# Start-up input casts and the early casts for later chunks in block 0 of a two-layer hybrid trunk kernel

A Trainium2 kernel in raw Bass for eight cores, reviewed for correctness before it was run.

## The reference

~~~python
import jax, jax.numpy as jnp
from jax import lax
import numpy as np
D_MODEL = 1024
BATCH = 8
SEQ = 8192
DEPTH = 2
DEC_BATCH = 32
DEC_SEQ = 64
PAST_LEN = 4096
CHUNK = 64
MLP_CHUNK = 128
HEAD_DIM = 64
D_A = 512
N_HEADS_A = D_A // HEAD_DIM
D_B = 256
POOL_WINDOWS = (2, 4, 8, 16)
N_POOL_GROUPS = len(POOL_WINDOWS)
POOL_GROUP_DIM = D_B // N_POOL_GROUPS
POOL_STATE = max(POOL_WINDOWS) - 1
D_C = 256
N_HEADS_C = D_C // HEAD_DIM
CONV_W = 3
D_MIX = D_A + D_B + D_C
D_IN = 2 * D_A + D_B + 3 * D_C
D_FF = -(-8 * D_MODEL // (3 * 256)) * 256
ALPHA = (2 * DEPTH) ** 0.25
BETA = (8 * DEPTH) ** -0.25
LN_EPS = 1e-5
kernel_name = 'hybrid_stream_gmlp_pool_shortconv_step'
def layer_norm(x, g, b):
    xf = x.astype(jnp.float32)
    mu = jnp.mean(xf, axis=-1, keepdims=True)
    var = jnp.mean(jnp.square(xf - mu), axis=-1, keepdims=True)
    return ((xf - mu) * lax.rsqrt(var + LN_EPS) * g.astype(jnp.float32) + b.astype(jnp.float32)).astype(x.dtype)
def chunk_mlp(u, v, w_spatial, b_spatial):
    bsz, s, _ = v.shape
    pad = (-s) % MLP_CHUNK
    vp = jnp.pad(v, ((0, 0), (0, pad), (0, 0)))
    n = (s + pad) // MLP_CHUNK
    vb = vp.reshape(bsz, n, MLP_CHUNK, N_HEADS_A, HEAD_DIM)
    blk = jnp.arange(MLP_CHUNK) // CHUNK
    mask = blk[None, :] <= blk[:, None]
    ws = jnp.where(mask[None], w_spatial, jnp.zeros((), w_spatial.dtype))
    z = jnp.einsum('hij,bnjhd->bnihd', ws, vb) + b_spatial.T[None, None, :, :, None]
    z = z.reshape(bsz, n * MLP_CHUNK, D_A)[:, :s]
    return u * z
def pool_mixer(xb, pool_prefix, pos0, w_pool, pool_scale):
    bsz, s, _ = xb.shape
    padded = jnp.concatenate([pool_prefix.astype(xb.dtype), xb], axis=1)
    cs = jnp.cumsum(padded.astype(jnp.float32), axis=1)
    cs = jnp.pad(cs, ((0, 0), (1, 0), (0, 0)))
    pos = pos0 + jnp.arange(s)
    end = POOL_STATE + 1
    groups = []
    for g, w in enumerate(POOL_WINDOWS):
        c0 = g * POOL_GROUP_DIM
        c1 = c0 + POOL_GROUP_DIM
        win = cs[:, end:end + s, c0:c1] - cs[:, end - w:end - w + s, c0:c1]
        cnt = jnp.minimum(pos + 1, w).astype(jnp.float32)[None, :, None]
        groups.append(win / cnt)
    pooled = jnp.stack(groups, axis=2)
    xg = xb.reshape(bsz, s, N_POOL_GROUPS, POOL_GROUP_DIM).astype(jnp.float32)
    diff = (pooled - xg).astype(xb.dtype)
    out = jnp.einsum('bsgc,gce->bsge', diff, w_pool).reshape(bsz, s, D_B) * pool_scale
    return out, padded[:, -POOL_STATE:]
def short_conv(gb, gc, h, conv_prefix, conv_w):
    s = h.shape[1]
    z = gc * h
    padded = jnp.concatenate([conv_prefix.astype(z.dtype), z], axis=1)
    y = conv_w[0] * padded[:, 0:s]
    for k in range(1, CONV_W):
        y = y + conv_w[k] * padded[:, k:k + s]
    return gb * y, padded[:, -(CONV_W - 1):]
def trunk_layer(x, pool_prefix, conv_prefix, pos0, ln_mix_g, ln_mix_b, w_in, v_norm_g, v_norm_b,
                w_spatial, b_spatial, w_pool, pool_scale, conv_w, w_out,
                ln_ffn_g, ln_ffn_b, w_gate, w_up, w_down):
    proj = jnp.einsum('bsd,de->bse', x, w_in)
    cuts = [D_A, 2 * D_A, 2 * D_A + D_B, 2 * D_A + D_B + D_C, 2 * D_A + D_B + 2 * D_C]
    u, v, xb, gb, gc, h = jnp.split(proj, cuts, axis=-1)
    v = layer_norm(v, v_norm_g, v_norm_b)
    out_a = chunk_mlp(u, v, w_spatial, b_spatial)
    out_b, pool_state = pool_mixer(xb, pool_prefix, pos0, w_pool, pool_scale)
    out_c, conv_state = short_conv(gb, gc, h, conv_prefix, conv_w)
    mix = jnp.einsum('bse,ed->bsd', jnp.concatenate([out_a, out_b, out_c], axis=-1), w_out)
    x = layer_norm(ALPHA * x + mix, ln_mix_g, ln_mix_b)
    hid = jax.nn.silu(jnp.einsum('bsd,df->bsf', x, w_gate)) * jnp.einsum('bsd,df->bsf', x, w_up)
    ffn = jnp.einsum('bsf,fd->bsd', hid, w_down)
    x = layer_norm(ALPHA * x + ffn, ln_ffn_g, ln_ffn_b)
    return x, pool_state, conv_state, v
def setup_inputs(seed: int = 0) -> dict:
    key = jax.random.key(seed)
    ks = jax.random.split(key, 24)
    f32 = jnp.float32
    nrm = lambda k, shp, sc: jax.random.normal(k, shp, f32) * sc
    return {
        'x_prompt': nrm(ks[0], (BATCH, SEQ, D_MODEL), 1.0),
        'x_sample': nrm(ks[1], (DEC_BATCH, DEC_SEQ, D_MODEL), 1.0),
        'state_pool': nrm(ks[2], (DEPTH, DEC_BATCH, POOL_STATE, D_B), 1.0),
        'state_conv': nrm(ks[3], (DEPTH, DEC_BATCH, CONV_W - 1, D_C), 1.0),
        'ln_mix_g': 1.0 + nrm(ks[4], (DEPTH, D_MODEL), 0.02),
        'ln_mix_b': nrm(ks[5], (DEPTH, D_MODEL), 0.02),
        'w_in': nrm(ks[6], (DEPTH, D_MODEL, D_IN), D_MODEL ** -0.5),
        'v_norm_g': 1.0 + nrm(ks[7], (DEPTH, D_A), 0.02),
        'v_norm_b': nrm(ks[8], (DEPTH, D_A), 0.02),
        'w_spatial': nrm(ks[9], (DEPTH, N_HEADS_A, MLP_CHUNK, MLP_CHUNK), MLP_CHUNK ** -0.5),
        'b_spatial': 1.0 + nrm(ks[10], (DEPTH, N_HEADS_A, MLP_CHUNK), 0.02),
        'w_pool': nrm(ks[11], (DEPTH, N_POOL_GROUPS, POOL_GROUP_DIM, POOL_GROUP_DIM), POOL_GROUP_DIM ** -0.5),
        'pool_scale': 1.0 + nrm(ks[12], (DEPTH, D_B), 0.1),
        'conv_w': nrm(ks[13], (DEPTH, CONV_W, D_C), CONV_W ** -0.5),
        'w_out': nrm(ks[14], (DEPTH, D_MIX, D_MODEL), BETA * D_MIX ** -0.5),
        'ln_ffn_g': 1.0 + nrm(ks[15], (DEPTH, D_MODEL), 0.02),
        'ln_ffn_b': nrm(ks[16], (DEPTH, D_MODEL), 0.02),
        'w_gate': nrm(ks[17], (DEPTH, D_MODEL, D_FF), D_MODEL ** -0.5),
        'w_up': nrm(ks[18], (DEPTH, D_MODEL, D_FF), D_MODEL ** -0.5),
        'w_down': nrm(ks[19], (DEPTH, D_FF, D_MODEL), BETA * D_FF ** -0.5),
    }
def reference(x_prompt, x_sample, state_pool, state_conv, ln_mix_g, ln_mix_b, w_in, v_norm_g, v_norm_b,
              w_spatial, b_spatial, w_pool, pool_scale, conv_w, w_out,
              ln_ffn_g, ln_ffn_b, w_gate, w_up, w_down):
    bp = x_prompt.shape[0]
    zero_pool = jnp.zeros((bp, POOL_STATE, D_B), x_prompt.dtype)
    zero_conv = jnp.zeros((bp, CONV_W - 1, D_C), x_prompt.dtype)
    yp, ys = x_prompt, x_sample
    pool_p, pool_s, conv_p, conv_s, v_s = [], [], [], [], []
    for l in range(DEPTH):
        params = (ln_mix_g[l], ln_mix_b[l], w_in[l], v_norm_g[l], v_norm_b[l],
                  w_spatial[l], b_spatial[l], w_pool[l], pool_scale[l], conv_w[l], w_out[l],
                  ln_ffn_g[l], ln_ffn_b[l], w_gate[l], w_up[l], w_down[l])
        yp, sp_pool, sp_conv, _ = trunk_layer(yp, zero_pool, zero_conv, 0, *params)
        ys, ss_pool, ss_conv, ss_v = trunk_layer(ys, state_pool[l], state_conv[l], PAST_LEN, *params)
        pool_p.append(sp_pool)
        conv_p.append(sp_conv)
        pool_s.append(ss_pool)
        conv_s.append(ss_conv)
        v_s.append(ss_v)
    new_pool_prompt = jnp.stack(pool_p, axis=0)
    new_pool_sample = jnp.stack(pool_s, axis=0)
    new_conv_prompt = jnp.stack(conv_p, axis=0)
    new_conv_sample = jnp.stack(conv_s, axis=0)
    new_chunk_v_sample = jnp.stack(v_s, axis=0)
    return (yp, ys, new_pool_prompt, new_pool_sample, new_conv_prompt, new_conv_sample, new_chunk_v_sample)
~~~

## The kernel before

This version passed the check below.

Parts that the change does not touch are left out, as marked.

~~~python
import contextlib
import math
import numpy as np
import concourse.bass as bass
import concourse.mybir as mybir
from concourse.bass_utils import run_bass_kernel_spmd
F32 = mybir.dt.float32
BF16 = mybir.dt.bfloat16
AF = mybir.ActivationFunctionType
ALU = mybir.AluOpType
D = 1024
DFF = 2816
NFC = 22
ALPHA = float(4 ** 0.25)
EPS = 1e-5
NSLOT = 14
NUNIT = 45
U_V, U_G, U_X, U_U, U_OUT0, U_GU0, U_DN0 = 0, 2, 4, 6, 8, 12, 34
N_CORES = 8
NCST = 66
class _Op:
    __slots__ = ("eng", "fn", "deps", "is_dma", "chan", "sig", "idx", "waits", "vc")
    def __init__(self, eng, fn, is_dma, chan):
        self.eng = eng
        self.fn = fn
# ... lines 26 to 30 left out
class Sched:
    ENGS = ("pe", "act", "dve", "pool", "sp")
    def __init__(self, nc):
# ... lines 34 to 37 left out
        self.n = 0
    def add(self, eng, fn, reads=(), writes=(), dma_chan=None):
        op = _Op(eng, fn, dma_chan is not None, dma_chan)
        op.idx = self.n
# ... lines 42 to 79 left out
    def _plan_waits(self):
        allops = sorted((op for e in self.ENGS for op in self.ops[e]), key=lambda o: o.idx)
        K = {e: {} for e in self.ENGS}
# ... lines 83 to 119 left out
    def emit(self, final_wait_eng="sp"):
# ... lines 121 to 134 left out
        with contextlib.ExitStack() as st:
            esem = {e: st.enter_context(nc.semaphore("s_" + e)) for e in self.ENGS}
            csem = {}
            for i, c in enumerate(chans):
                csem[c] = st.enter_context(nc.semaphore("c%d" % i))
# ... lines 140 to 144 left out
            def make(e):
                def body(eng):
                    for op in self.ops[e]:
                        todo = op.waits
                        for key, val in todo[:-1]:
                            eng.wait_ge(semof(key), val)
                        inst = op.fn(eng)
                        if todo:
# ... lines 153 to 155 left out
                        elif op.sig > 0:
                            inst.then_inc(esem[op.eng], 1)
                    if e == final_wait_eng:
                        for c in chans:
                            eng.wait_ge(csem[c], 16 * self.chan_count[c])
                return body
            for e in self.ENGS:
                if self.ops[e] or e == final_wait_eng:
                    engobj[e](make(e))
MAXC = 10
TW = MAXC * 128
# ... lines 167 to 177 left out
def build():
    nc = bass.Bass("TRN2", target_bir_lowering=False)
    NP = 8192
    def din(name, shape):
        return nc.dram_tensor(name, shape, F32, kind="ExternalInput").ap()
    def dout(name, shape):
        return nc.dram_tensor(name, shape, F32, kind="ExternalOutput").ap()
# ... lines 185 to 205 left out
    wbf = nc.dram_tensor("wbf", [2, NUNIT, 128, 2048], BF16).ap()
# ... lines 207 to 243 left out
    ps = nc.alloc_psum_tensor("ps", [128, 8, 512], F32)
# ... lines 245 to 258 left out
    SCK = [(0, 1056, [("xbuf", 0), ("xbuf", 1)]), (1056, 2112, [("pscr", 0), ("pscr", 1)]),
# ... lines 260 to 268 left out
    def hid_alias(f):
        if f < 8:
            return [("cat", f, s) for s in range(3)]
        if f < 12:
            lo, hi = (f - 8) * TW, (f - 7) * TW
            return [("vn", c) for c in range(MAXC) if c * 512 < hi and (c + 1) * 512 > lo]
        lo, hi = (f - 12) * TW // 2, (f - 11) * TW // 2
        out = []
        for a, b, ks in SCK:
            if a < hi and b > lo:
                out += ks
        return out
    HID_SCR = [("hid", f, s) for f in range(12, NFC) for s in range(3)]
    S = Sched(nc)
    st = {"pb": 0, "ld": 0, "io": 0, "t": 0.0, "xb": 0, "wb": False}
    later = []
    def after(us, fn, tag=None):
        later.append([st["t"] + us * 1000.0, fn, tag])
    def tick(tags=None, all_=False):
        i = 0
        while i < len(later):
            due, fn, tag = later[i]
            if all_ or due <= st["t"] or (tags is not None and tag in tags):
                later.pop(i)
                fn()
                i = 0
            else:
                i += 1
    def mm_time(n):
# ... lines 298 to 312 left out
    blocks = make_blocks()
    seq = [(bi, l, ui) for bi in range(len(blocks)) for l in range(2) for ui in range(NUNIT)]
    def emit_cast_load(n):
        _, l, ui = seq[n]
        s_ = n % NSLOT
        S.add("pool", lambda e: e.dma_start(out=ring[:, s_, :], in_=wun[l, ui]), writes=[("ring", s_)], dma_chan=("cv", s_))
    def emit_load(n):
        bi, l, ui = seq[n]
        if bi == 0:
            emit_cast_load(n)
            return
        s_ = n % NSLOT
        S.add("sp", lambda e: e.dma_start(out=ring[:, s_, :], in_=wbf[l, ui]),
              reads=[("wbf", l, ui)], writes=[("ring", s_)], dma_chan=("w", s_))
    kept = set()
    def use(n):
        assert n < st["ld"], (n, st["ld"])
        s_ = n % NSLOT
        bi, l, ui = seq[n]
        if bi == 0 and n not in kept and st["wb"]:
            kept.add(n)
            gate = [("cat", 3, 0)] if l == 0 and ui < U_OUT0 else []
            S.add("sp", lambda e: e.dma_start(out=wbf[l, ui], in_=ring[:, s_, :]),
                  reads=[("ring", s_)] + gate, writes=[("wbf", l, ui)], dma_chan=("wb", s_))
        return s_
# ... lines 338 to 343 left out
    def dram_rows(sub, c):
        src, dst = (xp, yp) if sub["kind"] == "p" else (xs, ys)
        r = sub["row"] + c * 128
        return src[r:r + 128, :], dst[r:r + 128, :]
    def chunks_of(bi):
        return [(sub, c, sub["c0"] + c) for sub in blocks[bi] for c in range(sub["nch"])]
    def load_xres(sub, c, cc, eng="pool"):
        src, _ = dram_rows(sub, c)
        S.add(eng, lambda e: e.dma_start(out=xres[:, cc, :], in_=src), writes=[("xres", cc)], dma_chan=("xl", cc, eng))
    held = {}
    def xslot(cc):
        s_ = st["xb"] % 4
        st["xb"] += 1
        if s_ in held:
            tick(tags=[("xT", held[s_])])
        held[s_] = cc
        return s_
    def transpose_chunk(cc, s_):
        b = alloc1()
        for k in range(8):
            S.add("pe", lambda e, k=k: e.transpose(out=psb(b)[:, k, :], in_=xbf[:, s_, k * 128:(k + 1) * 128], identity=idb[:]),
                  reads=[("xbf", s_), "idb"], writes=[PS(b)])
            mm_time(128)
        S.add("act", lambda e: e.copy(out=xT[:, :, cc * 128:(cc + 1) * 128], in_=psb(b)), reads=[PS(b)], writes=[("xT", cc)])
    def transpose_dma(cc, s_):
        S.add("sp", lambda e: e.dma_start_transpose(out=xT[:, :, cc * 128:(cc + 1) * 128], in_=xbf[:, s_, :]),
              reads=[("xbf", s_)], writes=[("xT", cc)], dma_chan=("xt", cc))
    fetch = {"list": [], "i": 0}
    def fetch_one():
        sub, c, cc = fetch["list"][fetch["i"]]
        fetch["i"] += 1
        s_ = xslot(cc)
        src, _ = dram_rows(sub, c)
        S.add("pool", lambda e: e.dma_start(out=xbf[:, s_, :], in_=src), writes=[("xbf", s_)], dma_chan=("xb", s_))
        return cc, s_
    def fetch_pend(cc, s_, us):
        def run():
            transpose_dma(cc, s_)
            if fetch["i"] < len(fetch["list"]):
                fetch_pend(*fetch_one(), 15.0)
        after(us, run, ("xT", cc))
    def need_xT(ccs):
        for cc in ccs:
            tick(tags=[("xT", cc)])
    def pdma(fn, reads=(), writes=()):
        ch = st["io"]
        st["io"] += 1
        return S.add("sp", fn, reads=list(reads), writes=list(writes), dma_chan=("pr", ch))
    pdma(lambda e: e.dma_start(out=idf[:], in_=ident), writes=["idf"])
    first = chunks_of(0)
    def cast_chunk(cc, lag):
        s_ = xslot(cc)
        S.add("act", lambda e: e.copy(out=xbf[:, s_, :], in_=xres[:, cc, :]), reads=[("xres", cc)], writes=[("xbf", s_)])
        after(lag, lambda: transpose_chunk(cc, s_), ("xT", cc))
    S.add("dve", lambda e: e.memset(mhalf, -0.5), writes=["mhalf"])
    S.add("act", lambda e: e.copy(out=idb[:], in_=idf[:]), reads=["idf"], writes=["idb"])
    load_xres(*first[0], eng="sp")
    cast_chunk(0, 0.0)
    for i in range(1, 4):
        after(1.75 * i - 0.3, lambda i=i: cast_chunk(i, 0.0), ("xT", i))
    brought = {0, 1, 2, 3}
    def bring(i, lag):
        if i not in brought:
            brought.add(i)
            cast_chunk(i, lag)
    for i in range(4, 10):
        after(1e9, lambda i=i: bring(i, 0.0), ("xT", i))
    S.add("dve", lambda e: e.memset(ptail, 0.0), writes=["ptail0", "ptail1"])
    S.add("dve", lambda e: e.memset(ctail, 0.0), writes=["ctail0", "ctail1"])
    def load_vn(l):
        S.add("sp", lambda e: e.dma_start(out=vng, in_=v_norm_g[l:l + 1, :].broadcast_to([128, 512])),
              writes=[("pscr", 0), ("pscr", 1)], dma_chan="pvg")
        S.add("sp", lambda e: e.dma_start(out=vnb, in_=v_norm_b[l:l + 1, :].broadcast_to([128, 512])),
              writes=[("pscr", 0), ("pscr", 1)], dma_chan="pvb")
    def load_ln(g, b, l, gate=[]):
        S.add("sp", lambda e: e.dma_start(out=lng[:], in_=g[l:l + 1, :].broadcast_to([128, D])),
              reads=gate, writes=["lng"], dma_chan="plg")
        S.add("sp", lambda e: e.dma_start(out=lnbt[:], in_=b[l:l + 1, :].broadcast_to([128, D])),
              reads=gate, writes=["lnbt"], dma_chan="plb")
    def load_states(l):
        S.add("sp", lambda e: e.dma_start(out=stin[0:60, 0, :], in_=spool[l]), writes=["stin"], dma_chan="si1")
        S.add("sp", lambda e: e.dma_start(out=stin[0:8, 1, :], in_=sconv[l]), writes=["stin2"], dma_chan="si2")
    stA = hid[:, 0:4096].bitcast(F32).rearrange("p (h j) -> p h j", j=128)
    onesb = hid[:, 8 * TW + 4096:8 * TW + 4160]
    stQ = xres[:, 8, :].rearrange("p (h j) -> p h j", j=64)
    stP = xres[:, 9, 0:512].rearrange("p (b j) -> p b j", j=128)
    KA = [("cat", j, s) for j in range(4) for s in range(3)]
    S.add("dve", lambda e: e.memset(onesb, 1.0), writes=["onesb"])
    pdma(lambda e: e.dma_start(out=cst_sb, in_=cst), writes=["cst"])
    def qdma(fn, writes):
        ch = st["io"]
        st["io"] += 1
        S.add("pool", fn, writes=writes, dma_chan=("pr", ch))
    emit_load(0)
    emit_load(1)
    for i in (1, 2, 3):
        load_xres(*first[i])
    for n in (2, 3, 4, 5):
        emit_load(n)
    load_xres(*first[4])
    load_xres(*first[5])
    qdma(lambda e: e.dma_start(out=stA, in_=wspT.rearrange("j l h i -> j (l h) i")), KA)
    qdma(lambda e: e.dma_start(out=bmat[:], in_=bsp), [("bmat", 0), ("bmat", 1)])
    for n in (6, 7):
        emit_load(n)
    load_xres(*first[6])
    load_xres(*first[7])
    qdma(lambda e: e.dma_start(out=stP, in_=wpb), [("xres", 9)])
    qdma(lambda e: e.dma_start(out=stQ[64:128, :, :], in_=wspQ.rearrange("j l h i -> j (l h) i")), [("xres", 8)])
    for n in (8, 9, 10, 11):
        emit_load(n)
    for n in range(12, NSLOT):
        emit_load(n)
    st["ld"] = NSLOT
    load_states(0)
    def setup_spatial():
        for l in range(2):
            s0, s1 = l * 16, l * 16 + 8
            S.add("act", lambda e, l=l, s0=s0: e.copy(out=wsT[:, s0:s0 + 8, :], in_=stA[:, l * 8:(l + 1) * 8, :]), reads=KA, writes=[("wsT", s0)])
            S.add("dve", lambda e, s0=s0: e.memset(wsT[64:128, s0:s0 + 8, 0:64], 0.0), writes=[("wsT", s0)])
            b3 = alloc1()
            for h in range(8):
                S.add("pe", lambda e, h=h, b3=b3, s0=s0: e.matmul(ps[(h % 2) * 64:(h % 2) * 64 + 64, b3, (h // 2) * 128:(h // 2 + 1) * 128],
                                                                 lhsT=onesb, rhs=wsT[:, s0 + h, :], start=True, stop=True),
                      reads=["onesb", ("wsT", s0)], writes=[PS(b3)])
            for j in range(4):
                S.add("dve", lambda e, l=l, j=j, b3=b3: e.scalar_tensor_tensor(
                    out=bmat[:, l * 4 + j, :], in0=ps[:, b3, j * 128:(j + 1) * 128], scalar=vbT[:, l, j:j + 1], in1=bmat[:, l * 4 + j, :],
                    op0=ALU.mult, op1=ALU.add),
                    reads=[PS(b3), "cst", ("bmat", l)], writes=[("bmat", l)])
    def setup_rest():
        for q in range(4):
            S.add("act", lambda e, q=q: e.activation(out=wpbd[:, q, :], in_=stP[:, q, :], func=AF.Copy, scale=pscale[:, q // 2, q % 2:q % 2 + 1]),
                  reads=[("xres", 9), "cst"], writes=["wpbd"])
        for l in range(2):
            s1 = l * 16 + 8
            S.add("dve", lambda e, s1=s1: e.memset(wsT[:, s1:s1 + 8, :], 0.0), writes=[("wsT", s1)])
            S.add("act", lambda e, l=l, s1=s1: e.copy(out=wsT[0:64, s1:s1 + 8, 0:64], in_=wsT[0:64, s1 - 8:s1, 0:64]),
                  reads=[("wsT", s1 - 8)], writes=[("wsT", s1)])
            S.add("act", lambda e, l=l, s1=s1: e.copy(out=wsT[64:128, s1:s1 + 8, 64:128], in_=stQ[64:128, l * 8:(l + 1) * 8, :]),
                  reads=[("xres", 8)], writes=[("wsT", s1)])
        S.add("dve", lambda e: e.memset(onesb[0:1, 0:1], 1.0), reads=["onesb"], writes=["onesb"] + [("vn", c) for c in range(8, MAXC)])
        load_xres(*first[8], eng="sp")
        load_xres(*first[9], eng="sp")
    def block_layer(bi, l, base):
        subs = blocks[bi]
        chs = chunks_of(bi)
        lastsub = subs[-1]
        final = (bi == len(blocks) - 1 and l == 1)
        nxt_l = 1 - l
        def R(n):
# ... lines 495 to 498 left out
        def v_apply(sub, c, banks):
            cc = sub["c0"] + c
            S.add("dve", lambda e: e.scalar_tensor_tensor(out=vnm[:, cc - 1:cc + 1], in0=vmv[:, cc - 1:cc + 1, 0], scalar=-1.0,
                                                          in1=vrs[:, cc - 1:cc + 1], op0=ALU.mult, op1=ALU.mult),
                  reads=[("vmv", cc - 1), ("vmv", cc), ("vrs", cc)], writes=[("vnm", cc)])
            for q in (c - 1, c):
                qq = sub["c0"] + q
                S.add("act", lambda e, qq=qq, b=banks[q]: e.activation(out=vn(qq), in_=ps[:, b, :], func=AF.Identity,
                                                                       scale=vrs[:, qq:qq + 1], bias=vnm[:, qq:qq + 1]),
                      reads=[PS(banks[q]), ("vrs", cc), ("vnm", cc)], writes=[("vn", qq)])
                if sub["kind"] == "s":
                    VG = [("pscr", 0), ("pscr", 1)]
                    S.add("dve", lambda e, q=q, qq=qq, b=banks[q]: e.scalar_tensor_tensor(
                        out=sscr[:, q % 2, :], in0=ps[:, b, :], scalar=vmv[:, qq, 0:1], in1=vng, op0=ALU.subtract, op1=ALU.mult),
                        reads=[("vmv", qq)] + VG, writes=[("sscr", q % 2), PS(banks[q])])
                    S.add("dve", lambda e, q=q, qq=qq: e.scalar_tensor_tensor(
                        out=vout[:, q, :], in0=sscr[:, q % 2, :], scalar=vrs[:, qq:qq + 1], in1=vnb, op0=ALU.mult, op1=ALU.add),
                        reads=[("sscr", q % 2), ("vrs", cc)] + VG, writes=["vout"])
        def v_stage(sub):
# ... lines 518 to 522 left out
            for c in range(sub["nch"]):
# ... lines 524 to 527 left out
                for kc in range(8):
                    w = (w0 if kc < 4 else w1)[:, kc % 4, :]
                    S.add("pe", lambda e, cc=cc, kc=kc, b=b, w=w: e.matmul(ps[:, b, :], lhsT=xT[:, kc, cc * 128:(cc + 1) * 128], rhs=w,
                                                                           start=(kc == 0), stop=(kc == 7)),
                          reads=[("xT", cc)] + RK(U_V + kc // 4), writes=[PS(b)])
                    mm_time(512)
                S.add("dve", lambda e, c=c, b=b: e.bn_stats(out=vst[:, c % 2, :], in_=ps[:, b, :]), reads=[PS(b)], writes=[("vst", c % 2)])
                S.add("dve", lambda e, c=c, cc=cc: e.bn_aggr(out=vmv[:, cc, :], in_=vst[:, c % 2, :]), reads=[("vst", c % 2)], writes=[("vmv", cc)])
                if c % 2 == 0:
                    if pend is not None:
# ... lines 538 to 547 left out
            if sample:
                S.add("sp", lambda e: e.dma_start(out=o_v[l].rearrange("(c p) d -> p c d", p=128), in_=vout),
                      reads=["vout"], dma_chan="ov")
            if sub is lastsub:
                done(base + U_V)
                done(base + U_V + 1)
        def f_stage(sub):
            sample = sub["kind"] == "s"
            nch, c0, si = sub["nch"], sub["c0"], sub["si"]
            T = nch * 128
            t0 = c0 * 128
            nseg, seglen = (4, 64) if sample else (1, 512)
            var = 1 if sample else 0
            LP, LC = nseg * (15 + seglen), nseg * (2 + seglen)
            xk = [("xT", c0 + c) for c in range(nch)]
            lastu = sub is lastsub
            def xb_seg(j):
# ... lines 565 to 583 left out
            if not sample:
                S.add("act", lambda e: e.copy(out=zbuf[:, :, 0:2], in_=ctail[:, l, :, :]), reads=["ctail%d" % l],
                      writes=[("zbuf", 0), ("zbuf", 1)] + (HID_SCR if sub["si"] == 0 else []))
                S.add("act", lambda e: e.copy(out=xbuf[:, :, 0:15], in_=ptail[:, l, :, :]), reads=["ptail%d" % l],
                      writes=[("xbuf", 0), ("xbuf", 1)])
            for j in range(2):
                b = fm_group(U_G, j)
                S.add("act", lambda e, j=j, b=b: e.copy(out=z_valid(j), in_=seg(ps[:, b, 0:T])), reads=[PS(b)], writes=[("zbuf", j)])
            if sample:
                for j in range(2):
                    b = alloc1()
                    S.add("pe", lambda e, j=j, b=b: e.matmul(ps[:, b, 0:60], lhsT=stin[0:60, 0, j * 128:(j + 1) * 128], rhs=idf[0:60, 0:60],
                                                             start=True, stop=True),
                          reads=["stin", "idf"], writes=[PS(b)])
                    S.add("act", lambda e, j=j, b=b: e.copy(out=xb_seg(j)[:, :, 0:15], in_=ps[:, b, 0:60].rearrange("p (s q) -> p s q", s=4)),
                          reads=[PS(b)], writes=[("xbuf", j)])
                    b = alloc1()
                    S.add("pe", lambda e, j=j, b=b: e.matmul(ps[:, b, 0:8], lhsT=stin[0:8, 1, j * 128:(j + 1) * 128], rhs=idf[0:8, 0:8],
                                                             start=True, stop=True),
                          reads=["stin2", "idf"], writes=[PS(b)])
                    S.add("act", lambda e, j=j, b=b: e.copy(out=z_seg(j)[:, :, 0:2], in_=ps[:, b, 0:8].rearrange("p (s q) -> p s q", s=4)),
                          reads=[PS(b)], writes=[("zbuf", j)])
                if l == 0:
# ... lines 607 to 609 left out
            A = pscr[:, 0, :]
            B = pscr[:, 1, :]
            AK, BK = ("pscr", 0), ("pscr", 1)
            def add(o, ok, a0, a1, ak):
                S.add("dve", lambda e: e.tensor_tensor(out=o, in0=a0, in1=a1, op=ALU.add), reads=ak, writes=[ok])
            def mac(o, ok, a0, sc, a1, rk):
                S.add("dve", lambda e: e.scalar_tensor_tensor(out=o, in0=a0, scalar=sc, in1=a1, op0=ALU.mult, op1=ALU.add), reads=rk, writes=[ok])
            def pool_diff(j):
                X, XK = xbuf[:, j, :], ("xbuf", j)
                Bv = B[:, 0:LP].rearrange("p (s q) -> p s q", s=nseg)[:, :, 15:]
                S.add("dve", lambda e: e.scalar_tensor_tensor(out=seg(cat(4 + j, t0, t0 + T)), in0=Bv, scalar=rw[:, j:j + 1],
                                                              in1=xb_valid(j), op0=ALU.mult, op1=ALU.subtract),
                      reads=[BK, XK, "cst"], writes=[("cat", 4 + j, si)])
                if sub["first"]:
                    rc = cst_sb[:, 4 + 15 * j:4 + 15 * (j + 1)]
                    S.add("dve", lambda e: e.tensor_tensor(out=A[:, 0:15], in0=B[:, 15:30], in1=rc, op=ALU.mult),
                          reads=[BK, "cst"], writes=[AK])
                    S.add("dve", lambda e: e.tensor_tensor(out=cat(4 + j, t0, t0 + 15), in0=A[:, 0:15], in1=X[:, 15:30], op=ALU.subtract),
                          reads=[AK, XK], writes=[("cat", 4 + j, si)])
            def pool0():
                X, XK = xbuf[:, 0, :], ("xbuf", 0)
# ... lines 631 to 633 left out
            def pool1a():
                X, XK = xbuf[:, 1, :], ("xbuf", 1)
# ... lines 636 to 641 left out
            CWK = ["cst"]
            def conv(j):
                ZK, YK = ("zbuf", j), ("ybuf", j)
# ... lines 645 to 647 left out
            for j in range(2):
                b = fm_group(U_G, 2 + j)
                S.add("dve", lambda e, j=j, b=b: e.tensor_tensor(out=z_valid(j), in0=z_valid(j), in1=seg(ps[:, b, 0:T]), op=ALU.mult),
                      reads=[PS(b), ("zbuf", j)], writes=[("zbuf", j)])
                S.add("act", lambda e, j=j: e.activation(out=seg(ybuf[:, j, 0:T]), in_=z_valid(j, 0), func=AF.Copy, scale=cw[:, l, j, 0:1]),
                      reads=[("zbuf", j)] + CWK, writes=[("ybuf", j)])
            if not sample:
                S.add("act", lambda e: e.copy(out=ctail[:, l, :, :], in_=zbuf[:, :, T:T + 2]), reads=[("zbuf", 0), ("zbuf", 1)],
                      writes=["ctail%d" % l])
            conv(0)
            conv(1)
            for j in range(2):
                b = fm_group(U_X, j)
                S.add("act", lambda e, j=j, b=b: e.copy(out=xb_valid(j), in_=seg(ps[:, b, 0:T])), reads=[PS(b)], writes=[("xbuf", j)])
            if not sample:
                S.add("act", lambda e: e.copy(out=ptail[:, l, :, :], in_=xbuf[:, :, T:T + 15]), reads=[("xbuf", 0), ("xbuf", 1)],
                      writes=["ptail%d" % l])
            pool0()
            for j in range(2):
                b = fm_group(U_X, 2 + j)
                S.add("dve", lambda e, j=j, b=b: e.tensor_tensor(out=cat(6 + j, t0, t0 + T), in0=ybuf[:, j, 0:T], in1=ps[:, b, 0:T], op=ALU.mult),
                      reads=[PS(b), ("ybuf", j)], writes=[("cat", 6 + j, si)])
            pool1a()
            if bi == 0 and l == 0 and sub["si"] == 0:
                setup_spatial()
            states = sample or sub["last"]
            m1, m2 = 15 * nseg, 2 * nseg
            if states:
                for j in range(2):
                    S.add("act", lambda e, j=j: e.copy(out=tl[:, j, 0:m1].rearrange("p (s q) -> p s q", s=nseg), in_=xb_seg(j)[:, :, seglen:seglen + 15]),
                          reads=[("xbuf", j)], writes=["tl"])
                    S.add("act", lambda e, j=j: e.copy(out=tl[:, j, 60:60 + m2].rearrange("p (s q) -> p s q", s=nseg), in_=z_seg(j)[:, :, seglen:seglen + 2]),
                          reads=[("zbuf", j)], writes=["tl"])
            def spatial(j):
                bz = alloc1()
                for c in range(nch):
                    for hh in range(2):
                        h = 2 * j + hh
                        sx = (l * 2 + var) * 8 + h
                        S.add("pe", lambda e, c=c, hh=hh, h=h, sx=sx: e.matmul(
                            ps[hh * 64:(hh + 1) * 64, bz, c * 128:(c + 1) * 128], lhsT=vn(c0 + c)[:, h * 64:(h + 1) * 64], rhs=wsT[:, sx, :],
                            start=True, stop=True),
                            reads=[("vn", c0 + c), ("wsT", (sx // 8) * 8)], writes=[PS(bz)])
                    mm_time(128)
                nb = T // seglen if sample else nch
                wb = seglen if sample else 128
                S.add("dve", lambda e: e.scalar_tensor_tensor(
                    out=sscr[:, j % 2, 0:T].rearrange("p (c i) -> p c i", c=nb),
                    in0=ps[:, bz, 0:T].rearrange("p (c i) -> p c i", c=nb), scalar=vgT[:, l, j:j + 1],
                    in1=bmat[:, l * 4 + j:l * 4 + j + 1, 0:wb].broadcast_to([128, nb, wb]), op0=ALU.mult, op1=ALU.add),
                    reads=[PS(bz), ("bmat", l), "cst"], writes=[("sscr", j % 2)])
            def u_part(j):
                bu = fm_group(U_U, j)
                S.add("dve", lambda e: e.tensor_tensor(out=cat(j, t0, t0 + T), in0=sscr[:, j % 2, 0:T], in1=ps[:, bu, 0:T], op=ALU.mult),
                      reads=[PS(bu), ("sscr", j % 2)], writes=[("cat", j, si)])
            for j in range(4):
                spatial(j)
                u_part(j)
                if j == 1:
                    pool1b()
                if bi == 0 and l == 0 and j >= 2 and si < 2:
                    bring(4 + 4 * si + j - 2, 1.5)
            if lastu:
                for un in range(U_G, U_OUT0):
                    done(base + un)
            if lastu and bi == 0:
                un = U_OUT0 + 2
                slot = ring[:, (base + un) % NSLOT, :].rearrange("p (k n) -> p k n", k=2)
                for j in range(2):
                    for hf in range(2):
                        b = alloc1()
                        S.add("pe", lambda e, j=j, hf=hf, b=b: e.matmul(ps[:, b, :], lhsT=wpbd[:, l * 2 + j, :], rhs=slot[:, j, hf * 512:(hf + 1) * 512],
                                                                        start=True, stop=True),
                              reads=["wpbd"] + RK(un), writes=[PS(b)])
                        S.add("act", lambda e, j=j, hf=hf, b=b: e.copy(out=slot[:, j, hf * 512:(hf + 1) * 512], in_=ps[:, b, :]),
                              reads=[PS(b)], writes=RK(un))
            if states:
                for o, m, dst, key in ((0, m1, sttm, "sttm"), (60, m2, sttm2, "sttm2")):
                    b = alloc1()
                    for j in range(2):
                        S.add("pe", lambda e, j=j, b=b, o=o, m=m: e.matmul(ps[0:m, b, j * 128:(j + 1) * 128], lhsT=tl[:, j, o:o + m], rhs=idf[:, :],
                                                                           start=True, stop=True),
                              reads=["tl", "idf"], writes=[PS(b)])
                    S.add("act", lambda e, b=b, m=m, dst=dst: e.copy(out=dst[0:m, :], in_=ps[0:m, b, 0:256]), reads=[PS(b)], writes=[key])
                if sample:
                    dpool, dconv = o_pool_s[l], o_conv_s[l]
                else:
                    dpool, dconv = o_pool_p[l], o_conv_p[l]
                S.add("sp", lambda e: e.dma_start(out=dpool, in_=sttm[0:m1, :]), reads=["sttm"], dma_chan=("so", 0, sample))
                S.add("sp", lambda e: e.dma_start(out=dconv, in_=sttm2[0:m2, :]), reads=["sttm2"], dma_chan=("so", 1, sample))
        def stage_a(cc, pb):
            XK = ("xres", cc)
            S.add("dve", lambda e: e.scalar_tensor_tensor(out=xres[:, cc, :], in0=xres[:, cc, :], scalar=ALPHA,
                                                          in1=ps[:, pb:pb + 2, :].rearrange("p a b -> p (a b)"),
                                                          op0=ALU.mult, op1=ALU.add, accum_out=lsum[:, cc:cc + 1]),
                  reads=[PS(pb), PS(pb + 1), XK], writes=[XK, ("lsum", cc)])
            S.add("dve", lambda e: e.tensor_scalar_mul(out=lneg[:, cc:cc + 1], in0=lsum[:, cc:cc + 1], scalar1=-1.0 / D),
                  reads=[("lsum", cc)], writes=[("lneg", cc)])
            junk = sscr[:, cc % 2, :].bitcast(BF16)
            S.add("act", lambda e: e.activation(out=junk, in_=xres[:, cc, :], func=AF.Square, bias=lneg[:, cc:cc + 1], scale=1.0,
                                                accum_out=lsq[:, cc:cc + 1]),
                  reads=[XK, ("lneg", cc)], writes=[("sscr", cc % 2), ("lsq", cc)])
            S.add("pool", lambda e: e.tensor_scalar(out=lrs[:, cc:cc + 1], in0=lsq[:, cc:cc + 1], scalar1=1.0 / D, scalar2=EPS,
                                                    op0=ALU.mult, op1=ALU.add),
                  reads=[("lsq", cc)], writes=[("lrs", cc)])
            S.add("pool", lambda e: e.tensor_tensor(out=lrs[:, cc:cc + 1], in0=lrs[:, cc:cc + 1], in1=mhalf[:, 0:1], op=ALU.pow),
                  reads=[("lrs", cc), "mhalf"], writes=[("lrs", cc)])
        def stage_b(sub, c, cc, make_bf, store, lag):
            XK = ("xres", cc)
            S.add("dve", lambda e: e.scalar_tensor_tensor(out=xres[:, cc, :], in0=xres[:, cc, :], scalar=lneg[:, cc:cc + 1], in1=lng[:],
                                                          op0=ALU.add, op1=ALU.mult),
                  reads=[XK, ("lneg", cc), "lng"], writes=[XK])
            S.add("dve", lambda e: e.scalar_tensor_tensor(out=xres[:, cc, :], in0=xres[:, cc, :], scalar=lrs[:, cc:cc + 1], in1=lnbt[:],
                                                          op0=ALU.mult, op1=ALU.add),
                  reads=[XK, ("lrs", cc), "lnbt"], writes=[XK])
            if make_bf:
                s_ = xslot(cc)
                S.add("act", lambda e: e.copy(out=xbf[:, s_, :], in_=xres[:, cc, :]), reads=[XK], writes=[("xbf", s_)])
                if bi == 0:
                    after(lag, lambda: transpose_chunk(cc, s_), ("xT", cc))
                else:
                    transpose_dma(cc, s_)
            if store:
                dst = dram_rows(sub, c)[1]
                S.add("pool", lambda e: e.dma_start(out=dst, in_=xres[:, cc, :]), reads=[XK], dma_chan=("ys", cc))
                if bi + 1 < len(blocks):
                    for nsub, nc_, ncc in chunks_of(bi + 1):
                        if ncc == cc:
                            after(12.0, lambda a=(nsub, nc_, ncc): load_xres(*a))
        def proj_mm(sub, cc, un0, nk, src, src_key, last):
            tick()
            pb = alloc2()
            for k in range(nk):
                w = R(un0 + k // 2).rearrange("p (k n) -> p k n", k=2)[:, k % 2, :]
                for hf in range(2):
                    S.add("pe", lambda e, k=k, hf=hf, w=w: e.matmul(ps[:, pb + hf, :], lhsT=src(k, cc * 128, (cc + 1) * 128),
                                                                    rhs=w[:, hf * 512:(hf + 1) * 512], start=(k == 0), stop=(k == nk - 1)),
                          reads=[(src_key, k, sub["si"])] + RK(un0 + k // 2), writes=[PS(pb), PS(pb + 1)])
                    mm_time(512)
                if last and k % 2 == 1:
                    done(base + un0 + k // 2)
            return pb
# ... lines 790 to 806 left out
        def gu_block(sub, g, fi, nf):
            f = 4 * g + fi
            t0 = sub["c0"] * 128
            T = sub["nch"] * 128
            t1 = t0 + T
            si = sub["si"]
            xk = [("xT", sub["c0"] + c) for c in range(sub["nch"])]
            banks = []
            for wi in range(2):
# ... lines 816 to 818 left out
                for kc in range(8):
                    nk = 2 if nf == 4 else 4
                    un = U_GU0 + 4 * g + kc // nk
                    w = R(un)[:, wi * 1024:(wi + 1) * 1024].rearrange("p (k n) -> p k n", k=nk)[:, kc % nk, fi * 128:(fi + 1) * 128]
                    S.add("pe", lambda e, kc=kc, b=b, w=w: e.matmul(ps[:, b, 0:T], lhsT=w, rhs=xT[:, kc, t0:t1], start=(kc == 0), stop=(kc == 7)),
                          reads=xk + RK(un), writes=[PS(b)])
                    mm_time(T)
            S.add("act", lambda e: e.activation(out=sscr[:, f % 2, 0:T], in_=ps[:, banks[0], 0:T], func=AF.Silu),
                  reads=[PS(banks[0])], writes=[("sscr", f % 2)])
            S.add("dve", lambda e: e.tensor_tensor(out=hidv(f, t0, t1), in0=sscr[:, f % 2, 0:T], in1=ps[:, banks[1], 0:T], op=ALU.mult),
                  reads=[PS(banks[1]), ("sscr", f % 2)], writes=[("hid", f, si)] + hid_alias(f))
        for sub in subs:
            if sub["kind"] == "s":
                load_vn(l)
            v_stage(sub)
            f_stage(sub)
            if bi == 0 and l == 0 and sub["si"] == 0:
                load_ln(ln_mix_g, ln_mix_b, 0, [("cat", 3, 0)])
                st["wb"] = True
# ... lines 838 to 865 left out
    with nc.allow_non_contiguous_dma(reason="tiny per-partition parameter loads"):
        S.emit(final_wait_eng="sp")
    return nc
def _consts():
# ... lines 870 to 881 left out
_WNAMES = ["ln_mix_g", "ln_mix_b", "ln_ffn_g", "ln_ffn_b", "v_norm_g", "v_norm_b"]
# ... lines 883 to 947 left out
~~~

## The change

The change aims to shorten the start of block 0. The first two input chunks are fetched through the SP queue. The bf16 casts of the first four chunks are issued up front, alternating between ScalarE and VectorE, with the PE transposes staggered by short lags. Chunks 4 to 9 are also cast earlier, one per head pair in the spatial loop, so their transposes finish before the next sub-block needs them.

~~~diff
--- before.py
+++ after.py
@@ -390,18 +390,18 @@
         st["io"] += 1
         return S.add("sp", fn, reads=list(reads), writes=list(writes), dma_chan=("pr", ch))
     pdma(lambda e: e.dma_start(out=idf[:], in_=ident), writes=["idf"])
     first = chunks_of(0)
-    def cast_chunk(cc, lag):
+    def cast_chunk(cc, lag, eng="act"):
         s_ = xslot(cc)
-        S.add("act", lambda e: e.copy(out=xbf[:, s_, :], in_=xres[:, cc, :]), reads=[("xres", cc)], writes=[("xbf", s_)])
+        S.add(eng, lambda e: (e.tensor_copy if eng == "dve" else e.copy)(out=xbf[:, s_, :], in_=xres[:, cc, :]), reads=[("xres", cc)], writes=[("xbf", s_)])
         after(lag, lambda: transpose_chunk(cc, s_), ("xT", cc))
     S.add("dve", lambda e: e.memset(mhalf, -0.5), writes=["mhalf"])
     S.add("act", lambda e: e.copy(out=idb[:], in_=idf[:]), reads=["idf"], writes=["idb"])
     load_xres(*first[0], eng="sp")
-    cast_chunk(0, 0.0)
-    for i in range(1, 4):
-        after(1.75 * i - 0.3, lambda i=i: cast_chunk(i, 0.0), ("xT", i))
+    load_xres(*first[1], eng="sp")
+    for i in range(4):
+        cast_chunk(i, (0.0, 0.0, 1.0, 3.0)[i], "dve" if i % 2 else "act")
     brought = {0, 1, 2, 3}
     def bring(i, lag):
         if i not in brought:
             brought.add(i)
@@ -435,9 +435,9 @@
         st["io"] += 1
         S.add("pool", fn, writes=writes, dma_chan=("pr", ch))
     emit_load(0)
     emit_load(1)
-    for i in (1, 2, 3):
+    for i in (2, 3):
         load_xres(*first[i])
     for n in (2, 3, 4, 5):
         emit_load(n)
     load_xres(*first[4])
@@ -704,10 +704,10 @@
                 spatial(j)
                 u_part(j)
                 if j == 1:
                     pool1b()
-                if bi == 0 and l == 0 and j >= 2 and si < 2:
-                    bring(4 + 4 * si + j - 2, 1.5)
+                if bi == 0 and l == 0 and si < 2 and 4 + 4 * si + j < MAXC:
+                    bring(4 + 4 * si + j, 3.0)
             if lastu:
                 for un in range(U_G, U_OUT0):
                     done(base + un)
             if lastu and bi == 0:
~~~

## The check

The check is the build for the chip, then a run in the instruction-level simulator with its race detector on. The run must end, and the outputs must be finite and agree with the reference within bounds. The ways it can end:

A. it passes
B. a data race: two accesses to the same memory (SBUF, PSUM or DRAM) that nothing orders, a PSUM bank conflict among them
C. a semaphore race: a wait that different increments can meet, or an increment or clear that is not ordered with a wait and can change what the wait sees
D. deadlock or hang: instructions wait on each other for ever, whether the build finds the cycle, the simulator stops, or the run times out
E. NaN or inf turns up in an output or on the way
F. wrong values: finite, but they differ from the reference by more than the check allows
G. a read of memory that was never written or still holds another tile's data, or an access out of bounds
H. the build refuses the kernel: no space, an operand or instruction that the hardware rules do not allow, or a check of the builder such as low-precision accumulation
I. the chip stops the program with an error

## The review, before the run

`Sched` orders operations by the sequence of `S.add` calls (`op.idx = self.n`) and by the keys in `reads` and `writes`. An operation can therefore wait only for a writer that was recorded before it. The review turns on recording order.

**`xres[:, 0..3, :]`, load against cast.** This place deserves the least trust.

- The old code recorded only `cast_chunk(0, 0.0)` at once. It wrapped casts 1 to 3 in `after(1.75 * i - 0.3, ...)`, so they were recorded at a later `tick`. By then all the start-up loads had been recorded.
- The new loop `for i in range(4): cast_chunk(i, ...)` calls `cast_chunk` directly. Only the transpose inside it is deferred. The copy is added immediately with `reads=[("xres", cc)]`.
- `xslot` does not delay it either. `st["xb"]` runs 0 to 3 and `held` is empty, so no tick happens.

Recording order at this point is:

1. `load_xres(*first[0], eng="sp")` and `load_xres(*first[1], eng="sp")`.
2. Casts 0 (ScalarE), 1 (VectorE), 2 (ScalarE) and 3 (VectorE).
3. Later, after `emit_load(0)` and `emit_load(1)`, `for i in (2, 3): load_xres(*first[i])`.

Casts 0 and 1 have writers and are ordered correctly. Casts 2 and 3 read keys `("xres", 2)` and `("xres", 3)` that have no earlier writer, so no RAW wait exists. The loads recorded afterwards become WAR successors and wait for the casts. The order is firmly the wrong way round: the copy reads `xres[:, 2, :]`, and only then may the DMA fill it.

Nothing visible writes those rows earlier. The setup aliases use rows 8 and 9 (`stQ`, `stP`). This is block 0, so no earlier contents exist. The simulator supplies NaN for this never-written SBUF.

**Consequence.** `xbf` slots 2 and 3 carry NaN. `transpose_chunk` moves it into `xT` columns 256–511. The v matmuls, the `fm_group` products and the `ptail`/`ctail` carries then take it in. The later load fills `xres` for the residual but does not redo the cast. The first improper event is the read itself; non-finite values follow from it.

**Race and deadlock.** The WAR wait orders cast 2 against load 2, and likewise for chunk 3, so this is not an unordered pair. Pool waits on ScalarE for load 2 and on VectorE for load 3. ScalarE waits on SP for `idf` and `xres` 0, and VectorE waits on SP for `xres` 1. None of these SP loads waits on Pool, so there is no cycle.

**`xbf` slots.** Four casts take slots 0 to 3. Chunks 4 to 7 reuse them, and `xslot` forces the held chunk's transpose through `tick(tags=[("xT", held[s_])])`. The `("xbf", s_)` key orders the rewrite. Safe.

**The `bring` change.** `4 + 4 * si + j < MAXC` gives 4 to 7 for `si` 0 and 8, 9 for `si` 1. `brought` prevents duplicates. Chunks 4 to 7 have their loads recorded in setup. Chunks 8 and 9 are loaded by `setup_rest`, whose call site is not shown. The old version already brought them in the same `f_stage` at j = 2 and 3, so a call before that stage also covers j = 0 and 1.

**PSUM.** Extra transposes can now fall in other gaps. Each allocates through `alloc1` and is keyed with `PS(b)`. The hidden allocation and pending-bank code leaves a small doubt about rotation.

**Closures, dtypes, channels.** `eng`, `cc` and `s_` are locals of `cast_chunk`, so there is no late binding. `e.tensor_copy` from fp32 to bf16 in SBUF is legal on VectorE. `("xl", 1, "sp")` is a distinct channel with its own count. No build rule is touched.

Between G and E the cause is the same. A simulator that reports only the NaN it finds would name E. The event that comes first is the read of rows no one has written.

Chances: A 2%, B 3%, C 1%, D 2%, E 40%, F 2%, G 48%, H 1%, I 1%.

Forecast: G

## The result

The version read memory that it had not written, or went out of bounds.

~~~text
RuntimeError: Attempt to read data for sbuf tensor xres (id: 7) accessed memory that's uninitialized
~~~

## The repair

A later version passed the same check. Against the failing version:

~~~diff
--- before.py
+++ after.py
@@ -393,20 +393,18 @@
     first = chunks_of(0)
     def cast_chunk(cc, lag, eng="act"):
         s_ = xslot(cc)
         S.add(eng, lambda e: (e.tensor_copy if eng == "dve" else e.copy)(out=xbf[:, s_, :], in_=xres[:, cc, :]), reads=[("xres", cc)], writes=[("xbf", s_)])
         after(lag, lambda: transpose_chunk(cc, s_), ("xT", cc))
     S.add("dve", lambda e: e.memset(mhalf, -0.5), writes=["mhalf"])
     S.add("act", lambda e: e.copy(out=idb[:], in_=idf[:]), reads=["idf"], writes=["idb"])
     load_xres(*first[0], eng="sp")
     load_xres(*first[1], eng="sp")
-    for i in range(4):
-        cast_chunk(i, (0.0, 0.0, 1.0, 3.0)[i], "dve" if i % 2 else "act")
     brought = {0, 1, 2, 3}
     def bring(i, lag):
         if i not in brought:
             brought.add(i)
             cast_chunk(i, lag)
     for i in range(4, 10):
         after(1e9, lambda i=i: bring(i, 0.0), ("xT", i))
     S.add("dve", lambda e: e.memset(ptail, 0.0), writes=["ptail0", "ptail1"])
     S.add("dve", lambda e: e.memset(ctail, 0.0), writes=["ctail0", "ctail1"])
@@ -450,18 +448,20 @@
     load_xres(*first[7])
     qdma(lambda e: e.dma_start(out=stP, in_=wpb), [("xres", 9)])
     qdma(lambda e: e.dma_start(out=stQ[64:128, :, :], in_=wspQ.rearrange("j l h i -> j (l h) i")), [("xres", 8)])
     for n in (8, 9, 10, 11):
         emit_load(n)
     for n in range(12, NSLOT):
         emit_load(n)
     st["ld"] = NSLOT
     load_states(0)
+    for i in range(4):
+        cast_chunk(i, (0.0, 0.0, 1.0, 3.0)[i], "dve" if i % 2 else "act")
     def setup_spatial():
         for l in range(2):
             s0, s1 = l * 16, l * 16 + 8
             S.add("act", lambda e, l=l, s0=s0: e.copy(out=wsT[:, s0:s0 + 8, :], in_=stA[:, l * 8:(l + 1) * 8, :]), reads=KA, writes=[("wsT", s0)])
             S.add("dve", lambda e, s0=s0: e.memset(wsT[64:128, s0:s0 + 8, 0:64], 0.0), writes=[("wsT", s0)])
             b3 = alloc1()
             for h in range(8):
                 S.add("pe", lambda e, h=h, b3=b3, s0=s0: e.matmul(ps[(h % 2) * 64:(h % 2) * 64 + 64, b3, (h // 2) * 128:(h // 2 + 1) * 128],
                                                                  lhsT=onesb, rhs=wsT[:, s0 + h, :], start=True, stop=True),
~~~

## Which parts matter

Each of these was run through the same check:

- only the part of the repair at lines 402 to 403 (from `for i in range(4):`) of the failing version: read memory that it had not written, or went out of bounds ("RuntimeError: Attempt to read data for sbuf tensor xT (id: 9) accessed memory that's uninitialized")
- only the part of the repair at lines 459 to 459 (from `def setup_spatial():`) of the failing version: read memory that it had not written, or went out of bounds, as before

## Why

**The fault.** The copies of input chunks 2 and 3 were recorded before the DMAs that fill their source rows. `S.add` numbers operations in call order (`op.idx = self.n`). Ordering comes from the keys in `reads` and `writes`, so a read can wait only for a write recorded earlier.

**Order of recording in the failing version:**

1. `load_xres(*first[0], eng="sp")` and `load_xres(*first[1], eng="sp")` write `("xres", 0)` and `("xres", 1)`.
2. `for i in range(4):` calls `cast_chunk` directly. It adds four copies at once, chunks 0 and 2 on ScalarE and chunks 1 and 3 on VectorE. The lags `(0.0, 0.0, 1.0, 3.0)` delay only the transpose, which is the part wrapped in `after`.
3. Much further down, `for i in (2, 3):` with `load_xres(*first[i])` records the loads of rows 2 and 3.

Copies 0 and 1 have earlier writers and are ordered correctly. Copies 2 and 3 have none, so no wait holds them back until the data arrives. By the key scheme the later loads should wait for the copies, which makes the wrong order certain; the dependency code itself is left out. Either way a copy reads rows of `xres` that nothing has filled, and the simulator stops there: `Attempt to read data for sbuf tensor xres (id: 7) accessed memory that's uninitialized`.

The earlier version did not have this problem. It deferred the whole of casts 1 to 3, copy included, with `after(1.75 * i - 0.3, ...)`. They were recorded at a later tick, after the loads.

**What the repair does.** It moves the two-line cast loop, unchanged, below `load_states(0)`. By then all four loads are recorded, so each copy gets a proper read-after-write dependency. This is a cure: the copies now read loaded data.

In the lines shown, no ScalarE operation is recorded between the old and new positions, so that engine's instruction order is the same. VectorE now runs the memsets of `ptail`, `ctail` and `onesb` before its two copies.

**What the partial runs decide.** Both halves of the move are needed.

- With only the early loop removed, the run fails on `xT`. The block 0 input of chunks 0 to 3 is then never cast, because `brought = {0, 1, 2, 3}` and the fallback covers only `range(4, 10)`. The v matmuls read columns that no transpose wrote.
- With only the late loop added, the early loop still copies rows 2 and 3 before their loads, and the run fails as before.

**What has nothing to do with it.** The repair keeps the `eng` argument of `cast_chunk`, the ScalarE/VectorE split, the lags, the SP load of chunk 1 and the wider `bring` condition, and it passes. None of these is at fault.

**What is not settled.** The message names the tensor and not the row, so it does not show whether copy 2 or copy 3 tripped first. Placing the loop directly after the loads of chunks 2 and 3 should also suffice by the same rule; not run.

## On a chip

The fault would do harm on a chip: the copies would take whatever bytes SBUF held in rows 2 and 3, and block 0 would compute with the wrong input for those chunks, with no wait to prevent it. This rests on the code's recording order and keys; no run on a chip is shown.

## The review in hindsight

The review was right in both cause and letter. The deciding step was listing the `S.add` calls in recording order and noticing that "Only the transpose inside it is deferred. The copy is added immediately". That left copies 2 and 3 with no earlier writer. The check that `xslot` triggers no tick on the first four calls also holds.

It gave G 48% and E 40%, a near tie. The account of NaN flowing through `xbf` into `xT` and the matmuls describes what would follow if the read were let through. The run stopped at the read of `xres`, so that chain was never reached. The review did say that the read comes first, and that settled its choice.

Its clearance of the `bring` change agrees with the repaired version, which keeps that change and passes.

## What to carry to other kernels

Where a scheduler derives waits from the order in which operations are recorded, moving a consumer earlier in the source can drop its wait silently. When a deferred call becomes a direct one, check which part of it still runs late: here only the transpose did, and the copy became immediate. For every read key of a moved operation, find the write that is recorded before it. When moving such an operation, remove it from the old place and add it at the new one; the partial runs show that either half alone still fails.
